# A change to a kernel

A Trainium2 kernel in raw Bass. Each change is traced through the code before it is run; then its result is given, and at the end why.

## The inputs

From the reference program:

~~~python
D_MODEL = 1024
BATCH = 1
SEQ = 512
DEPTH = 1
DEC_BATCH = 8
DEC_SEQ = 1
PAST_LEN = 4096
PAGE_SIZE = 128
D_RNN = D_MODEL
RG_BLOCKS = 16
RG_BW = D_RNN // RG_BLOCKS
CONV_W = 4
RG_C = 8.0
GLA_HEADS = 4
GLA_DK = D_MODEL // 2
GLA_DV = D_MODEL
GLA_DKH = GLA_DK // GLA_HEADS
GLA_DVH = GLA_DV // GLA_HEADS
GLA_RANK = 16
GLA_TAU = 16.0
GLA_CHUNK = 64
N_GROUPS = 4
EXP_PER_GROUP = 8
N_EXPERTS = N_GROUPS * EXP_PER_GROUP
D_EXPERT = 512
TOP_K = 2
MOE_BLOCK = 128
ALPHA = (2.0 * DEPTH) ** 0.25
BETA = (8.0 * DEPTH) ** -0.25
LN_EPS = 1e-5
RMS_EPS = 1e-6
N_IN = 2 * D_RNN + 2 * GLA_DK + 2 * GLA_DV + GLA_RANK + 2 * D_MODEL
kernel_name = 'hawk_gla_hiermoe_deepnorm_adaln_step'
F32 = jnp.float32
~~~

The reference program's inputs, by name, type and shape:

~~~text
x_prompt: float32 [1, 512, 1024]
x_sample: float32 [8, 1, 1024]
state_conv: float32 [1, 8, 3, 1024]
state_rglru: float32 [1, 8, 1024]
state_gla: float32 [1, 8, 4, 128, 256]
c_prompt: float32 [1, 1024]
c_sample: float32 [8, 1024]
w_mod: float32 [1, 1024, 6144]
b_mod: float32 [1, 6144]
w_in: float32 [1, 1024, 7184]
b_in: float32 [1, 7184]
conv_w: float32 [1, 4, 1024]
conv_b: float32 [1, 1024]
rg_wa: float32 [1, 16, 64, 64]
rg_ba: float32 [1, 1024]
rg_wx: float32 [1, 16, 64, 64]
rg_bx: float32 [1, 1024]
rg_lambda: float32 [1, 1024]
gla_wa2: float32 [1, 16, 512]
gla_ba: float32 [1, 512]
gla_norm_g: float32 [1, 256]
p_a: float32 [1, 1024, 1024]
p_b: float32 [1, 1024, 1024]
w_o: float32 [1, 1024, 1024]
ln1_g: float32 [1, 1024]
ln1_b: float32 [1, 1024]
w_grp: float32 [1, 1024, 4]
b_grp: float32 [1, 4]
w_exp: float32 [1, 1024, 32]
b_exp: float32 [1, 32]
we_gate: float32 [1, 32, 1024, 512]
we_up: float32 [1, 32, 1024, 512]
we_down: float32 [1, 32, 512, 1024]
ln2_g: float32 [1, 1024]
ln2_b: float32 [1, 1024]
~~~

## The kernel

This version passes the check below. Parts that the changes do not touch are left out, as marked.

~~~python
from contextlib import ExitStack
import concourse.bass as bass
from concourse import mybir
F32 = mybir.dt.float32
I32 = mybir.dt.int32
ACT = mybir.ActivationFunctionType
ALU = mybir.AluOpType
AX = mybir.AxisListType.X
P = 128
D = 1024
KD = D // P
T = 512
NS = 8
NT = T + NS
HALF = NT // 2
TILES = 5
ORDER = (4, 0, 1, 2, 3)
LAST_ORDER = (0, 1, 2, 3, 4)
# ... lines 19 to 22 left out
CH = 64
NCH = T // CH
RANK = 16
TAU = 16.0
NG = 4
EPG = 8
# ... lines 29 to 43 left out
LN_EPS = 1e-5
RMS_EPS = 1e-6
# ... lines 46 to 51 stand in the diff
R_CONVW = 41
R_CONVB = 45
# ... lines 54 to 56 left out
R_BIN = 49
R_MISC = 56
ROWS = 57
EARLY_MOD = 4
LATE_MOD = {("rx", 1): 4, ("rx", 3): 5, ("ry", 1): 6, ("ry", 3): 7, ("rx", 5): 8, ("rx", 7): 9, ("ry", 5): 10, ("ry", 7): 11}
def plan_jobs():
    jobs = [("pack", 0)] + [("xt", i) for i in range(TILES)] + [("modT", 0)]
# ... lines 64 to 72 left out
    jobs += [("qk", c) for c in range(8)] + [("al", 0)] + [("la", c) for c in range(HEADS)]
    for g in range(2):
        jobs += [("vs", g), ("v", 2 * g), ("v", 2 * g + 1)]
    jobs += [("kt", i) for i in range(4)]
    for n in range(NCH):
        jobs += [("ds", n), ("gg", n), ("os", n)]
    for c in range(4):
# ... lines 80 to 88 stand in the diff
            jobs.append(("lg", ORDER[p - 2]))
        jobs.append(("wo", ORDER[p]))
        if p >= 1:
            jobs.append(("ht", ORDER[p - 1]))
    jobs += [("lg", ORDER[3]), ("ht", ORDER[4]), ("lg", ORDER[4]), ("rk", 0), ("table", 0), ("plan", 0)]
    return jobs
# ... lines 95 to 102 stand in the diff
def ring_slot(t):
    if t == len(WTILES) - 1:
        return 2
    return (t + 1) % 2
def ring_plan():
    last, turns, plan = {}, {}, []
    for t in range(len(WTILES)):
# ... lines 110 to 114 left out
RING = ring_plan()
def build(nc, t, outs):
# ... lines 117 to 121 left out
    with ExitStack() as ctx:
        def sem(name):
            return ctx.enter_context(nc.semaphore(name))
        MEM = 53100
        mem = ctx.enter_context(nc.sbuf_tensor("mem", [P, MEM], F32))
        ps = ctx.enter_context(nc.psum_tensor("ps", [P, 8, 512], F32))
        def area(at, *shape):
            n = 1
            for s in shape:
                n *= s
            v = mem[:, at:at + n]
            if len(shape) == 2:
                v = v.rearrange("p (a b) -> p a b", b=shape[1])
            if len(shape) == 3:
                v = v.rearrange("p (a b c) -> p a b c", b=shape[1], c=shape[2])
            return v
        ring = [area(s * WT, KD, 512) for s in range(9)]
        B = 3 * WT
        hT = area(B, KD, NT)
        O = area(B + 4160, KD, NT)
        TB = B + 8320
# ... lines 143 to 147 left out
        G = area(6 * WT, KD, NT)
        A0 = 6 * WT + 6144
        A = area(A0, KD, NT)
        Q = area(A0 + 4160, KD, NT)
# ... lines 152 to 154 left out
        Z = area(Z0, KD, NT)
# ... lines 156 to 163 left out
        S = [area(Z0, HEADS, DVH), area(Z0 + 1040, HEADS, DVH)]
# ... lines 165 to 186 left out
        x_tok = area(X0, TILES, D)
# ... lines 188 to 201 left out
        def keep(*shape):
            n = 1
            for s in shape:
                n *= s
            v = area(small[0], *shape)
            small[0] += n
            assert small[0] <= MEM, small[0]
            return v
# ... lines 210 to 214 left out
        fp = keep(KD, ROWS)
# ... lines 216 to 228 left out
        mv = keep(4)
        wpair = keep(TILES, 2)
        fmv = keep(TILES, 4)
        xmv = fmv
        wa2 = area(2 * WT + 2048, 512)
        al = area(2 * WT + 2560, NT)
        scan_mask = area(2 * WT + 3080, NT)
# ... lines 236 to 241 stand in the diff
            for s in shape:
                n *= s
            v = area(rt[0], *shape)
            rt[0] += n
            assert rt[0] <= TB + 2944, rt[0] - TB
# ... lines 247 to 259 left out
        before = rtmp(TILES + 1, NE)
# ... lines 261 to 265 left out
        row = rtmp(3)
# ... lines 267 to 288 left out
        outrow = [area(TB + 2944, D), v_samp]
        job_done = sem("job_done")
        slot_free = [sem(f"slot_free{s}") for s in range(3)]
        w_in_slot = [sem(f"w_in_slot{s}") for s in range(3)]
# ... lines 293 to 299 stand in the diff
        mod_w_in = sem("mod_w_in")
        mod_ready = sem("mod_ready")
# ... lines 302 to 305 left out
        act_step = sem("act_step")
        dve_step = sem("dve_step")
# ... lines 308 to 323 left out
        ya_ready = sem("ya_ready")
# ... lines 325 to 341 left out
        o_done = sem("o_done")
        o_copied = sem("o_copied")
# ... lines 344 to 348 left out
        st_out = [sem(f"st_out{j}") for j in range(2)]
# ... lines 350 to 355 left out
        mod_back = sem("mod_back")
        g2_in = sem("g2_in")
# ... lines 358 to 363 stand in the diff
        lnp_in = sem("lnp_in")
        hf_ready = sem("hf_ready")
# ... lines 366 to 386 left out
        tr_done = pair("tr_done")
        acT_ready = pair("acT_ready")
# ... lines 389 to 398 stand in the diff
        sum_read = sem("sum_read")
        fin_q = sem("fin_q")
# ... lines 401 to 405 left out
        def rows(i):
            return P if i < 4 else NS
        def slot_banks(job):
            s = 2 * (INDEX[job] % 3)
            return ps[:, s:s + 2, :]
        def two_halves(job):
            return slot_banks(job)[:, :, 0:HALF]
        def halves(v):
            return v.rearrange("p (h n) -> p h n", h=2)
        def await_job(eng, job):
# ... lines 416 to 427 stand in the diff
                name, col = WTILES[n]
                s, before, _ = RING[n]
                if before is not None:
                    sp.wait_ge(w_used, before + 1)
                sp.dma_start(ring[s], t[name][0][:, col:col + 512].rearrange("(k p) n -> p k n", p=P))\
                  .then_inc(w_in_slot[s], 16)
            def load_late_mod(m):
                if m > EARLY_MOD:
                    sp.wait_ge(job_done, INDEX[("mod", m - 1)] + 1)
# ... lines 437 to 442 left out
            sp.dma_start(alpha_w[:], t["w_in"][0][:, 5120:5136].rearrange("(k p) n -> p k n", p=P)).then_inc(small_in, 16)
# ... lines 444 to 456 left out
            sp.wait_ge(job_done, INDEX[("pack", 0)] + 1)
            sp.dma_start(bias_v, t["b_in"][0:1, 3 * D:4 * D].to_broadcast([P, D])).then_inc(bias_in, 16)
            def load_state(b):
                if b >= 2:
                    sp.wait_ge(st_out[b % 2], 16 * (b // 2))
                    sp.wait_ge(job_done, INDEX[("os", b - 2)] + 1)
                else:
                    sp.wait_ge(job_done, INDEX[("kt", 3)] + 1)
# ... lines 465 to 470 left out
            sp.dma_start(vs_dram, v_samp[0:NS, :]).then_inc(vs_out, 16)
# ... lines 472 to 479 left out
            for b in range(NS):
                sp.wait_ge(st_ready, b + 1)
                if b + 1 < NS:
                    load_v(b + 1)
                sp.dma_start(new_gla_s[0, b].rearrange("h k v -> k h v"), st[b % 2]).then_inc(st_out[b % 2], 16)
                if b + 2 < NS:
                    load_state(b + 2)
                if b == 4:
# ... lines 488 to 507 stand in the diff
                if m < 2:
                    sp.dma_start(to, w.rearrange("o (p k) n -> p (o k) n", p=P)).then_inc(we_in[3 * slot + m], 16)
                else:
                    sp.dma_start(to.rearrange("p (h a) n -> p h (a n)", h=2),
                                 w.rearrange("o (h p c) n -> p (o h) (c n)", h=2, c=2)).then_inc(we_in[3 * slot + m], 16)
            def store_hf(p):
# ... lines 514 to 520 stand in the diff
            sp.wait_ge(outs_ready, 1)
            sp.dma_start(new_conv_p[0, 0], outrow[0][0:3, :]).then_inc(out_sem, 16)
# ... lines 523 to 528 left out
            sp.wait_ge(job_done, INDEX[("wo", ORDER[4])] + 1)
# ... lines 530 to 535 left out
            sp.wait_ge(job_done, INDEX[("lg", ORDER[4])] + 1)
# ... lines 537 to 545 left out
            with sp.Fori(1, NE // SLOTS + 1) as i:
                for j in range(SLOTS):
                    with sp.If(n > i * SLOTS + j):
                        e = sp.value_load(plan[0:1, bass.ds(i * SLOTS + (j + LD_EXPERT), 1)], min_val=0, max_val=NE - 1)
                        after = sp.value_load(plan[0:1, bass.ds(i * SLOTS + (j + LD_AFTER), 1)], min_val=0, max_val=NBLK)
# ... lines 551 to 557 stand in the diff
                sp.wait_ge(we_in[s], 16)
# ... lines 559 to 569 stand in the diff
                dst = y_prompt[0][i * P:i * P + r, :] if i < 4 else y_sample.rearrange("b o d -> (b o) d")
                sp.dma_start(dst, ft[i][0:r, :]).then_inc(out_sem, 16)
            sp.wait_ge(out_sem, 16 * (4 + TILES))
            sp.wait_ge(s_out, 16)
            for j in range(2):
                sp.wait_ge(st_out[j], 16 * (NS // 2))
        @block.gpsimd
        def _(pool):
            steps = [0]
            def link(ins):
                steps[0] += 1
                ins.then_inc(pool_step, 1)
                pool.wait_ge(pool_step, steps[0])
# ... lines 583 to 608 left out
            link(pool.memset(scan_mask[:, T:NT], 0.0))
            pool.sem_inc(consts, 1)
# ... lines 611 to 617 stand in the diff
            link(pool.iota(ii[:, 0:NE], pattern=[[1, NE]], base=-99, channel_multiplier=0))
            link(pool.tensor_copy(j32[:], ii[:, 0:NE]))
# ... lines 620 to 646 left out
                link(pool.memset(xg[j], 0.0))
            pool.wait_ge(idx_ready, 1)
# ... lines 649 to 655 stand in the diff
            for j in range(2):
                pool.tensor_copy(gidx[j], idx[:, j, 0:1]).then_inc(gidx_copied, 1)
# ... lines 658 to 661 left out
            pool.dma_start(g2s[0:NS, :], mod_dram[0:NS, 5 * D:6 * D]).then_inc(g2_in, 16)
# ... lines 663 to 668 left out
            def scatter(i, j):
                pool.wait_ge(moved[j], i * 16 + 16)
# ... lines 671 to 677 stand in the diff
                    yb[j], None, bounds_check=QT * PAIRS - 1, oob_is_err=False).then_inc(moved[j], 16)
            def two_blocks(i):
# ... lines 680 to 697 left out
        def _(sc):
            steps = [0]
            def link(ins):
                steps[0] += 1
                ins.then_inc(act_step, 1)
                sc.wait_ge(act_step, steps[0])
# ... lines 704 to 711 left out
            for r, m, src in packs:
                sc.dma_start(packrows[r:r + m, :], src).then_inc(pack_in, 16)
            for c0, m, src in ((0, 512, t["gla_ba"]), (512, 256, t["gla_norm_g"]), (768, RANK, b_in[:, 5120:5136])):
                sc.dma_start(packrows[R_MISC:R_MISC + 1, c0:c0 + m], src).then_inc(pack_in, 16)
# ... lines 716 to 721 left out
            await_job(sc, ("pack", 0))
            link(sc.activation(fp[:], slot_banks(("pack", 0))[:, 0, :].rearrange("p (k r) -> p k r", r=64)[:, :, 0:ROWS],
                               ACT.Copy))
            sc.sem_inc(slot_free[0], 1)
            sc.activation(cs[:], fp[:, :, R_C:R_C + 9], ACT.Silu).then_inc(cs_ready, 1)
            def copy_mod(m):
                await_job(sc, ("mod", m))
# ... lines 729 to 736 left out
                sc.sem_inc(freed(("mod", m)), 1)
            for i in range(TILES):
                if i == 0:
                    root_x(1, 2, 5)
                await_job(sc, ("xt", i))
                v = slot_banks(("xt", i)).rearrange("p h (k n) -> p (h k) n", k=4)[:, :, 0:rows(i)]
                sc.activation(hT[:, :, i * P:i * P + rows(i)], v, ACT.Copy).then_inc(freed(("xt", i)), 1)
            sc.wait_ge(early_done, 1)
            for g in range(2):
                sc.activation(mod_sb[0:9, g * 512:(g + 1) * 512], ps[32 * g:32 * g + 9, 6, :], ACT.Copy).then_inc(mod_ready, 1)
            sc.wait_ge(modT_ready, 1)
            sc.wait_ge(slot_free[INDEX[("xt", 4)] % 3], INDEX[("xt", 4)] // 3 + 1)
# ... lines 749 to 753 left out
            sc.activation(lam[:, 3, :], lam[:, 2, :], ACT.Ln, bias=1.0).then_inc(lam_a, 1)
# ... lines 755 to 757 left out
            for g in range(2):
                for c in range(4 * g, 4 * g + 4):
                    await_job(sc, ("rx", c))
                    link(sc.activation(halves(A[:, c, :]), two_halves(("rx", c)), ACT.Identity,
                                       bias=fp[:, c, R_BIN:R_BIN + 1]))
                    sc.sem_inc(freed(("rx", c)), 1)
# ... lines 764 to 768 left out
                for c in range(4 * g, 4 * g + 4):
                    await_job(sc, ("ry", c))
                    link(sc.activation(halves(O[:, c, :]), two_halves(("ry", c)), ACT.Gelu_apprx_tanh,
                                       bias=fp[:, c, R_BIN + 1:R_BIN + 2]))
                    sc.sem_inc(freed(("ry", c)), 1)
# ... lines 774 to 778 left out
                    if c >= 2:
                        sc.wait_ge(ya_ready, c - 1)
                    for name, job, row in (("r", "ra", R_BA), ("i", "ri", R_BX)):
                        await_job(sc, (job, c))
                        link(sc.activation(halves(rg[name][c % 2]), two_halves((job, c)), ACT.Sigmoid,
                                           bias=fp[:, c, row:row + 1]))
                        sc.sem_inc(freed((job, c)), 1)
# ... lines 786 to 790 left out
            for c in range(8):
                await_job(sc, ("qk", c))
                sc.activation(halves(Q[:, c, :]), two_halves(("qk", c)), ACT.Identity,
                              bias=fp[:, c, R_BIN + 2:R_BIN + 3]).then_inc(freed(("qk", c)), 1)
            await_job(sc, ("al", 0))
            link(sc.activation(halves(al[0:RANK, :]), two_halves(("al", 0))[0:RANK], ACT.Identity,
                               bias=fp[0:RANK, 6, R_MISC:R_MISC + 1]))
            sc.sem_inc(freed(("al", 0)), 1)
            sc.sem_inc(al_ready, 1)
            sc.wait_ge(ya_ready, KD)
            for c in range(HEADS):
                await_job(sc, ("la", c))
                sc.activation(halves(L[:, c, :]), two_halves(("la", c)), ACT.Identity,
                              bias=fp[:, c, R_MISC:R_MISC + 1]).then_inc(freed(("la", c)), 1)
            sc.wait_ge(nabs_ready, 1)
            link(sc.activation(EX[:], EX[:], ACT.Exp))
            sc.activation(EX[:], EX[:], ACT.Ln, bias=1.0).then_inc(log_ready, 1)
# ... lines 808 to 812 left out
            for i in range(4):
                await_job(sc, ("kt", i))
                ins = sc.activation(kout_tok[:, i, :], slot_banks(("kt", i))[:, 0, :], ACT.Copy)
                ins.then_inc(freed(("kt", i)), 1)
            sc.sem_inc(kt_ready, 1)
            def gate(c):
                await_job(sc, ("gg", c))
                sc.activation(halves(G[:, c, :]), two_halves(("gg", c)), ACT.Silu, bias=fp[:, c, R_BIN + 4:R_BIN + 5])\
                  .then_inc(freed(("gg", c)), 1)
            sc.wait_ge(mod_out, 16)
            for n in range(NCH):
                gate(n)
                sc.wait_ge(o_done, n + 1)
# ... lines 826 to 828 left out
                sc.activation(o_tok[:, n, :], ps[:, 7, :], ACT.Copy).then_inc(o_copied, 1)
            sc.wait_ge(os_added, NCH)
# ... lines 831 to 840 left out
            def merge_gate(job, c):
                dst, row = (Z, 5) if job == "ga" else (Q, 6)
                await_job(sc, (job, c))
                link(sc.activation(halves(dst[:, c, :]), two_halves((job, c)), ACT.Sigmoid,
                                   bias=fp[:, c, R_BIN + row:R_BIN + row + 1]))
                sc.sem_inc(freed((job, c)), 1)
                sc.sem_inc(sig_ready, 1)
            sc.wait_ge(o_copied, NCH)
# ... lines 849 to 851 left out
            merge_gate("ga", 0)
            normalise_two(1)
            merge_gate("ga", 1)
            normalise_two(2)
# ... lines 856 to 871 stand in the diff
                if g < 3:
                    ins.then_inc(mix_ready, 1)
# ... lines 874 to 876 left out
            sc.sem_inc(freed(("wo", 4)), 1)
            for p, i in enumerate(ORDER):
                for k in range(2):
                    sc.wait_ge(rstd_q, 2 + 2 * p + k + 1)
                    sc.activation(mv[0:rows(i), 2:3], mv[0:rows(i), 1:2], ACT.Sqrt).then_inc(rstd_a, 1)
                await_job(sc, ("ht", i))
                if p >= 2:
                    await_job(sc, ("lg", ORDER[p - 2]))
                v = slot_banks(("ht", i)).rearrange("p h (k n) -> p (h k) n", k=4)[:, :, 0:rows(i)]
                link(sc.activation(hfT[p % 2][:, :, 0:rows(i)], v, ACT.Copy))
                sc.sem_inc(freed(("ht", i)), 1)
# ... lines 888 to 901 left out
            def two_blocks(i):
                for j in range(2):
                    with sc.If(n > i * 2 + j):
                        sc.wait_ge(gu_done, i * 2 + (j + 3))
                        sc.wait_ge(act_ready[j], i + 1)
                        sc.activation(sg[j][64:128, :], ps[0:64, 2 + j, 0:QD], ACT.Silu).then_inc(sg_ready[j], 1)
# ... lines 908 to 912 left out
                        sc.activation(acT[j].rearrange("p c h s -> p (c h s)"), ps[:, 6 + j, 0:P], ACT.Copy)\
                          .then_inc(acT_ready[j], 1)
            with sc.Fori(0, NBLK // 2 // RUN) as run:
# ... lines 916 to 922 stand in the diff
                    for k in range(2):
                        sc.activation(share[p][k][0:r, 0:r], ident[0:r, 0:r], ACT.Copy, scale=wpair[0:r, i, k:k + 1])\
                          .then_inc(share_ready, 1)
            for p, i in enumerate(LAST_ORDER):
                r = rows(i)
# ... lines 928 to 930 left out
        def _(v):
            steps = [0]
            def link(ins):
                steps[0] += 1
                ins.then_inc(dve_step, 1)
                v.wait_ge(dve_step, steps[0])
# ... lines 937 to 943 left out
            def layer_rstd(r, answer):
                roots[0] += 1
                v.wait_ge(answer, roots[0])
# ... lines 947 to 953 stand in the diff
                link(v.tensor_scalar_add(xmv[0:r, i, 1:2], xmv[0:r, i, 1:2], LN_EPS))
            def x_normal(i):
                r = rows(i)
                if i >= 2:
                    await_job(v, ("xt", i - 2))
                link(v.tensor_scalar(xn[i % 2][0:r, :], x_tok[0:r, i, :], xmv[0:r, i, 0:1], xmv[0:r, i, 3:4],
# ... lines 960 to 978 left out
            for g in range(2, 4):
                v.tensor_copy(mod_sb[0:9, g * 512:(g + 1) * 512], ps[32 * g:32 * g + 9, 6, :]).then_inc(mod_ready, 1)
            await_job(v, ("modT", 0))
# ... lines 982 to 984 left out
            v.sem_inc(freed(("modT", 0)), 1)
            v.sem_inc(modT_ready, 1)
            v.wait_ge(slot_free[INDEX[("xt", 4)] % 3], INDEX[("xt", 4)] // 3 + 1)
# ... lines 988 to 1000 left out
            def conv(c):
                v.wait_ge(rx_ready, c + 1)
                if c >= 2:
                    await_job(v, ("ri", c - 2))
# ... lines 1005 to 1014 left out
            def recur(c):
# ... lines 1016 to 1030 left out
                v.sem_inc(ya_ready, 1)
# ... lines 1032 to 1036 left out
            v.wait_ge(freed(("la", 3)), INDEX[("la", 3)] // 3 + 1)
            v.wait_ge(freed(("la", 2)), INDEX[("la", 2)] // 3 + 1)
            v.wait_ge(freed(("la", 1)), INDEX[("la", 1)] // 3 + 1)
# ... lines 1040 to 1055 left out
            def take_v(j):
                await_job(v, ("v", j))
# ... lines 1058 to 1060 left out
                v.sem_inc(freed(("v", j)), 1)
                v.sem_inc(v_ready, 1)
            def take_v_samples(g):
                await_job(v, ("vs", g))
# ... lines 1065 to 1068 left out
                v.sem_inc(freed(("vs", g)), 1)
# ... lines 1070 to 1087 left out
            def add_samples(n):
                await_job(v, ("os", n))
                link(v.tensor_tensor(o_samp, o_samp, slot_banks(("os", n))[:, 0, 0:DVH], ALU.add))
                v.sem_inc(freed(("os", n)), 1)
                v.sem_inc(os_added, 1)
            for n in range(NCH):
                q = 64 * (n % 2)
                v.wait_ge(at_done, n + 1)
                if n >= 2:
                    v.wait_ge(o_done, n - 1)
# ... lines 1098 to 1106 left out
                await_job(v, ("ds", n))
                if n >= 1:
                    v.wait_ge(o_done, n)
# ... lines 1110 to 1117 left out
                v.sem_inc(freed(("ds", n)), 1)
# ... lines 1119 to 1134 left out
            def gate_outputs(m):
                await_job(v, ("ot", m))
                for d in range(2):
                    if m < 4:
                        o = slot_banks(("ot", m))[:, d, :].rearrange("p (h i) -> p h i", h=HEADS)
                        g = G[:, d:KD:2, P * m:P * m + P]
                    else:
                        o = slot_banks(("ot", m))[:, d, 0:P].rearrange("p (h i) -> p h i", h=HEADS)[:, :, 0:NS]
                        g = G[:, d:KD:2, T:NT]
                    link(v.scalar_tensor_tensor(g, o, fp[:, 4 + d, R_MISC:R_MISC + 1], g, ALU.mult, ALU.mult))
# ... lines 1145 to 1166 stand in the diff
            def modvec(k, i):
                if k == 3:
                    return g2b if i < 4 else g2s[0:NS, :]
                return bc[:, k, :] if i < 4 else mod_s[0:NS, k, :]
            def add_route_bias(i):
                r = rows(i)
                await_job(v, ("lg", i))
# ... lines 1174 to 1176 left out
                v.sem_inc(freed(("lg", i)), 1)
            v.wait_ge(lnp_in, 32)
            for p, i in enumerate(ORDER):
# ... lines 1180 to 1186 left out
                else:
                    await_job(v, ("wo", i))
                    link(v.tensor_tensor(uh, slot_banks(("wo", i))[0:r], modvec(0, i).rearrange("p (h n) -> p h n", h=2),
                                         ALU.mult))
                    v.sem_inc(freed(("wo", i)), 1)
# ... lines 1192 to 1201 left out
                if p >= 2:
                    v.wait_ge(hf_out[p % 2], 16 * (p // 2))
                    await_job(v, ("ht", ORDER[p - 2]))
# ... lines 1205 to 1231 left out
            for i in range(TILES):
                gb = g_eq[:, i, :].unsqueeze(2).to_broadcast([P, NG, EPG])
# ... lines 1234 to 1251 left out
            await_job(v, ("rk", 0))
# ... lines 1253 to 1296 left out
            await_job(v, ("table", 0))
# ... lines 1298 to 1303 left out
            await_job(v, ("plan", 0))
# ... lines 1305 to 1312 left out
            def take_result(i, j):
                v.wait_ge(dn_done, i * 2 + (j + 3))
                v.wait_ge(moved[j], i * 16 + 16)
                v.tensor_copy(yb[j], ps[:, 4 + j, 0:QD]).then_inc(y_ready[j], 1)
# ... lines 1317 to 1334 left out
            for k in range(2):
                v.tensor_scalar_mul(share[0][k], ident, wpair[:, LAST_ORDER[0], k:k + 1]).then_inc(first_share, 1)
# ... lines 1337 to 1363 left out
        def _(pe):
            def start(job):
                n = INDEX[job]
                if n >= 3:
                    pe.wait_ge(slot_free[n % 3], n // 3)
                return slot_banks(job)
            def done(ins):
                ins.then_inc(job_done, 1)
            tiles = [0]
            def weight_tile():
                s, _, turn = RING[tiles[0]]
                tiles[0] += 1
                pe.wait_ge(w_in_slot[s], 16 * turn)
                return ring[s]
            def tile_used():
                pe.sem_inc(w_used, 1)
# ... lines 1380 to 1386 left out
            def project(job, w, col, m, src):
                out = start(job)
                for h in range(2):
                    ins = project_half(out, h, w, col, m, src)
                done(ins)
# ... lines 1392 to 1446 left out
            def last_of_tile(job):
                pe.wait_ge(job_done, INDEX[job] + 1)
                tile_used()
# ... lines 1450 to 1515 left out
            for n in range(NCH):
                q, tile = 64 * (n % 2), n // 2
                cols = slice(n * CH, (n + 1) * CH)
# ... lines 1519 to 1532 left out
                gate = start(("gg", n))
                project_half(gate, 0, w, (n % 4) * P, P, hT)
                pe.wait_ge(attm_ready, n + 1)
                if n >= 1:
                    pe.wait_ge(s_ready, n)
                    pe.wait_ge(o_copied, n)
# ... lines 1539 to 1548 left out
                ins.then_inc(o_done, 1)
# ... lines 1550 to 1560 left out
            def turn_outputs(m):
                pe.wait_ge(on_ready, min(8 * m + 8, 8 * 4) // 2 + (1 if m == 4 else 0))
                out = start(("ot", m))
                for d in range(2):
                    if m == 4:
                        ins = pe.transpose(out[:, d, 0:P], o_samp[:, d * P:d * P + P], ident[:])
                        continue
                    to = out[:, d, :].rearrange("p (h n i) -> p h n i", h=HEADS, n=2)
                    for n in range(2):
                        for h in range(2):
# ... lines 1571 to 1591 stand in the diff
                    ins = pe.transpose(out[0:m, k // 4, (k % 4) * P:(k % 4 + 1) * P], src[:, k, :], ident[:])
                done(ins)
            def turn_hf(p):
                i = ORDER[p]
                r = rows(i)
# ... lines 1597 to 1602 left out
            def logits(p):
                i = ORDER[p]
                r = rows(i)
                pe.wait_ge(hfT_ready, p + 1)
                out = start(("lg", i))
                for k in range(KD):
# ... lines 1609 to 1615 stand in the diff
                out = start(("wo", i))
                if i == 4:
                    for k in range(KD):
                        for g in range(4):
                            ins = pe.matmul(out[32 * g:32 * g + NS, 0, 0:256], Z[:, k, T:NT],
# ... lines 1621 to 1651 left out
            for k in range(3):
                ins = pe.matmul(out[0:1, 0, k * NBLK:(k + 1) * NBLK], plan_f[:, k:k + 1], ident[:, 0:NBLK],
# ... lines 1654 to 1660 stand in the diff
            def gate_up(j, slot):
                for k in range(KD):
                    for q in range(QT):
                        w = ring[UNITS[slot][q // 2]]
                        ins = pe.matmul(ps[CAP * q:CAP * q + CAP, 2 + j, 0:QD], xT[j][:, k, :],
# ... lines 1666 to 1684 left out
            def finish(i, j):
# ... lines 1686 to 1689 left out
                for slot in range(SLOTS):
                    with pe.If(lies == slot):
                        pe.wait_ge(we_in[3 * slot + 2], key // SLOT_KEYS * 16)
                        down(j, slot)
            def start_block(i, j):
# ... lines 1695 to 1698 left out
                for slot in range(SLOTS):
                    with pe.If(lies == slot):
                        for m in range(2):
                            pe.wait_ge(we_in[3 * slot + m], key // SLOT_KEYS * 16)
                        gate_up(j, slot)
                pe.wait_ge(xg_in[1 - j], i * 16 + 16 * (1 + j))
                pe.wait_ge(xT_ready[1 - j], i + (1 + j))
                transpose_rows(1 - j)
# ... lines 1707 to 1713 stand in the diff
                                       ident[0:64, 0:64])
                ins.then_inc(tr_done[j], 1)
# ... lines 1716 to 1735 left out
            with pe.If(last[0] > last[1]):
                finish(last[0] - 1, 0)
# ... lines 1738 to 1744 stand in the diff
                    for k in range(2):
                        ins = pe.matmul(ps[0:r, 2 * (p % 4) + h, :], share[p][k][0:r, 0:r], yp[i][0:r, k, 512 * h:512 * h + 512],
                                        start=(k == 0), stop=(k == 1))
                    ins.then_inc(sum_done, 1)
_INS = ["x_prompt", "x_sample", "state_conv", "state_rglru", "state_gla", "c_prompt", "c_sample", "w_mod", "b_mod",
        "w_in", "b_in", "conv_w", "conv_b", "rg_wa", "rg_ba", "rg_wx", "rg_bx", "rg_lambda", "gla_wa2", "gla_ba",
# ... lines 1751 to 1768 left out
~~~

## The check

Each version is built for the chip and then run in the instruction-level simulator with its race detector on. The run must end, and the outputs must be finite and agree with the reference within bounds. A version can fail by a data race, a semaphore race, a deadlock, NaN or inf, wrong values, a read of memory that it has not written, or a refusal by the build. The simulator fills memory that was never written with NaN and refuses most reads of bytes that still belong to an earlier tile.

## Change 1, to the kernel above

~~~diff
--- before.py
+++ after.py
@@ -46,6 +46,11 @@
 BIG = 1e30
 MAX = 3.4e38
 WT = KD * 512
+MERGE = (("ga", 1), ("gb", 0), ("gb", 1), ("pa", 0), ("pa", 1), ("pb", 0), ("pb", 1))
+PRODUCTS = 7
+ONE, SIX, FIVE, SEVEN, TWO, THREE, FOUR = range(1, PRODUCTS + 1)
+AFTER_PA = PRODUCTS * 5
+AFTER_PB = PRODUCTS * 7
 R_C = 0
 R_CONVST = 9
 R_H0 = 33
@@ -80,9 +85,7 @@
         jobs.append(("ga", c))
         if c:
             jobs.append(("ot", c - 1))
-    jobs += [("pa", 0), ("ot", 3), ("pa", 1), ("ot", 4), ("pa", 2), ("pa", 3)]
-    for a, b, g in (("ga", "pa", 1), ("gb", "pb", 0), ("gb", "pb", 1)):
-        jobs += [(a, c) for c in range(4 * g, 4 * g + 4)] + [(b, c) for c in range(4 * g, 4 * g + 4)]
+    jobs += [("ot", 3), ("ot", 4)]
     jobs += [("rlT", 0), ("hlT", 0)]
     for p in range(TILES):
         if p >= 2:
@@ -95,8 +98,8 @@
 JOBS = plan_jobs()
 INDEX = {job: n for n, job in enumerate(JOBS)}
 WTILES = ([("w_in", c) for c in (0, 1024, 512, 1536, 2048, 2560, 3072, 3584, 4096, 4608)]
-          + [("w_in", 5136), ("p_a", 0), ("w_in", 5136 + 512), ("p_a", 512)]
-          + [("w_in", 6160), ("p_b", 0), ("w_in", 6160 + 512), ("p_b", 512)]
+          + [("w_in", 5136), ("w_in", 5136 + 512), ("w_in", 6160), ("w_in", 6160 + 512)]
+          + [("p_a", 0), ("p_a", 512), ("p_b", 0), ("p_b", 512)]
           + [("w_o", 0), ("w_o", 512)])
 MOD_TILES = 0
 EARLY = 512 * EARLY_MOD
@@ -236,6 +239,11 @@
         v_samp = keep(D)
         g2s = v_samp
         q_base = keep(1)
+        lhs_sum = [area(B + 4160 + 1024 * j, 4, 256) for j in range(4)]
+        rhs_sum = [area(TB + 1040 * j, 4, HALF) for j in range(3)] + [keep(4, HALF)]
+        u2 = keep(2, HALF)
+        c22 = area(TB + 3120, 2, HALF)
+        part = v_samp[:, 0:2 * HALF].rearrange("p (j n) -> p j n", j=2)
         rt = [TB]
         def rtmp(*shape):
             n = 1
@@ -293,7 +301,7 @@
         w_used = sem("w_used")
         rows_clear = sem("rows_clear")
         pack_in = sem("pack_in")
-        x_in = [sem(f"x_in{i}") for i in range(TILES)]
+        rows_in = [sem(f"rows_in{i}") for i in range(TILES)]
         early_in = [sem(f"early_in{k}") for k in range(KD)]
         early_done = sem("early_done")
         bmod_in = sem("bmod_in")
@@ -358,6 +366,12 @@
         yb_ready = sem("yb_ready")
         sig_ready = sem("sig_ready")
         z_ready = sem("z_ready")
+        product_done = sem("product_done")
+        sums_ready = sem("sums_ready")
+        p1_copied = sem("p1_copied")
+        p_taken = sem("p_taken")
+        c11_taken = sem("c11_taken")
+        c_taken = sem("c_taken")
         s_out = sem("s_out")
         mix_ready = sem("mix_ready")
         outs_ready = sem("outs_ready")
@@ -389,10 +403,7 @@
         dn_done = sem("dn_done")
         y_ready = pair("y_ready")
         started = sem("started")
-        pe_turns = sem("pe_turns")
-        pool_turns = sem("pool_turns")
-        sp_turns = sem("sp_turns")
-        yp_in = [sem(f"yp_in{i}") for i in range(TILES)]
+        turned = sem("turned")
         first_share = sem("first_share")
         share_ready = sem("share_ready")
         sum_done = sem("sum_done")
@@ -416,12 +427,18 @@
             eng.wait_ge(job_done, INDEX[job] + 1)
         def freed(job):
             return slot_free[INDEX[job] % 3]
+        def product_bank(b):
+            return ps[:, 2 * b:2 * b + 2, 0:HALF]
+        def merged(s):
+            name, g = MERGE[s]
+            return (Z if name in ("ga", "pa") else Q), 4 * g
+        EARLY_T, LATE_T = slice(0, HALF), slice(HALF, NT)
         block = ctx.enter_context(nc.Block())
         @block.sync
         def _(sp):
             for i in range(4):
-                sp.dma_start(x_tok[:, i, :], t["x_prompt"][0, i * P:(i + 1) * P, :]).then_inc(x_in[i], 16)
-            sp.dma_start(x_tok[0:NS, 4, :], t["x_sample"].rearrange("b o d -> (b o) d")).then_inc(x_in[4], 16)
+                sp.dma_start(x_tok[:, i, :], t["x_prompt"][0, i * P:(i + 1) * P, :]).then_inc(rows_in[i], 16)
+            sp.dma_start(x_tok[0:NS, 4, :], t["x_sample"].rearrange("b o d -> (b o) d")).then_inc(rows_in[4], 16)
             for k in range(KD):
                 sp.dma_start(early_w[k], t["w_mod"][0, k * P:(k + 1) * P, 0:EARLY]).then_inc(early_in[k], 16)
             def load_tile(n):
@@ -488,20 +505,18 @@
                     load_tile(MOD_TILES + 10)
             sp.wait_ge(s_ready, NCH)
             sp.dma_start(new_gla_p[0, 0].rearrange("h k v -> k h v"), S[NCH % 2]).then_inc(s_out, 16)
-            load_tile(MOD_TILES + 11)
-            load_tile(MOD_TILES + 12)
-            load_tile(MOD_TILES + 13)
-            load_tile(MOD_TILES + 14)
-            sp.wait_ge(job_done, INDEX[("pa", 7)] + 1)
+            for n in range(11, 17):
+                load_tile(n)
+            sp.wait_ge(o_done, NCH)
+            load_tile(len(WTILES) - 1)
+            load_tile(17)
+            sp.wait_ge(product_done, AFTER_PA)
             sp.dma_start(bc.rearrange("p v d -> p (v d)"), mod_dram[8:9, 2 * D:5 * D].to_broadcast([P, 3 * D]))\
               .then_inc(mod_back, 16)
             sp.wait_ge(yb_ready, 2 * TILES)
             for v, name in enumerate(("ln1_g", "ln1_b")):
                 sp.dma_start(lnp[:, v, :], t[name][0:1, :].to_broadcast([P, D])).then_inc(lnp_in, 16)
-            sp.wait_ge(o_done, NCH)
-            load_tile(len(WTILES) - 1)
-            for n in range(MOD_TILES + 15, len(WTILES) - 1):
-                load_tile(n)
+            load_tile(18)
             def load_expert(slot, m, e):
                 w = t[("we_gate", "we_up", "we_down")[m]][0, bass.ds(e, 1) if not isinstance(e, int) else slice(e, e + 1)]
                 to = ring[UNITS[slot][m]]
@@ -514,7 +529,7 @@
                 i = ORDER[p]
                 sp.wait_ge(hf_ready, p + 1)
                 sp.dma_start(hf_dram[i * P:i * P + rows(i), :], hf[p % 2][0:rows(i), :]).then_inc(hf_out[p % 2], 16)
-            sp.wait_ge(job_done, INDEX[("pb", 7)] + 1)
+            sp.wait_ge(product_done, AFTER_PB)
             sp.dma_start(mod_s[0:NS].rearrange("p v d -> p (v d)"), mod_dram[0:NS, 2 * D:5 * D]).then_inc(mod_back, 16)
             for m in range(3):
                 load_expert(0, m, 0)
@@ -551,7 +566,7 @@
                         for m in range(3):
                             if m != 1:
                                 sp.wait_ge(gu_done if m == 0 else dn_done, after + 2)
-                                sp.sem_inc(sp_turns, 1)
+                                sp.sem_inc(turned, 1)
                             sp.wait_ge(we_in[3 * j + m], i * 16)
                             load_expert(j, m, e)
             for s in range(3 * SLOTS):
@@ -559,11 +574,11 @@
             for j, at in ((0, N_EVEN), (1, N_ODD)):
                 m = sp.value_load(plan[0:1, at:at + 1], min_val=0, max_val=NBLK // 2)
                 sp.wait_ge(moved[j], m * 16 + 16)
-                sp.sem_inc(sp_turns, 1)
+                sp.sem_inc(turned, 1)
             for i in LAST_ORDER:
                 r = rows(i)
                 sp.dma_start(yp[i][0:r], pair_dram[2 * P * i:2 * P * i + 2 * r, :].rearrange("(p k) d -> p k d", k=2))\
-                  .then_inc(yp_in[i], 16)
+                  .then_inc(rows_in[i], 16)
             for p, i in enumerate(LAST_ORDER):
                 sp.wait_ge(y_out_ready, p + 1)
                 r = rows(i)
@@ -611,7 +626,7 @@
             pool.wait_ge(mod_out, 16)
             link(pool.memset(area(GE, 1128 + DVH), 0.0))
             pool.sem_inc(qz_clear, 1)
-            pool.wait_ge(yb_ready, 2 * TILES)
+            pool.wait_ge(z_ready, 2)
             ii = iota_i.bitcast(I32)
             link(pool.iota(ii[:, 0:NG], pattern=[[1, NG]], base=-99, channel_multiplier=0))
             link(pool.tensor_copy(j4[:], ii[:, 0:NG]))
@@ -649,7 +664,7 @@
             for j in range(2):
                 pool.wait_ge(hf_out[j], 16 * (3 - j))
             def gather(j):
-                pool.sem_inc(pool_turns, 1)
+                pool.sem_inc(turned, 1)
                 pool.indirect_dma_start(xg[j], None, hf_dram.rearrange("t (q d) -> (t q) d", q=QT),
                                         bass.IndirectOffsetOnAxis(ap=gidx[j][:, 0:1], axis=0),
                                         bounds_check=QT * NT - 1, oob_is_err=False).then_inc(xg_in[j], 16)
@@ -671,7 +686,7 @@
                 pool.tensor_copy(sidx[j], column(i * 2 + j, 1)).then_inc(sidx_copied, 1)
                 pool.wait_ge(sidx_copied, i * 2 + (j + 1))
                 pool.wait_ge(y_ready[j], i + 2)
-                pool.sem_inc(pool_turns, 1)
+                pool.sem_inc(turned, 1)
                 pool.indirect_dma_start(
                     pair_dram.rearrange("t (q d) -> (t q) d", q=QT),
                     bass.IndirectOffsetOnAxis(ap=sidx[j][:, 0:1], axis=0),
@@ -856,16 +871,35 @@
             merge_gate("ga", 2)
             normalise_two(3)
             normalise_rows(o_samp, 2 * NCH).then_inc(on_ready, 1)
-            for c in range(3, 8):
-                merge_gate("ga", c)
-            for c in range(8):
-                merge_gate("gb", c)
+            merge_gate("ga", 3)
+            for s in range(len(MERGE)):
+                sc.wait_ge(product_done, PRODUCTS * s + ONE)
+                if s:
+                    sc.wait_ge(c_taken, 2 * s)
+                sc.activation(u2, product_bank(0), ACT.Copy).then_inc(p1_copied, 1)
+                if MERGE[s][0] not in ("ga", "gb"):
+                    continue
+                dst, c0 = merged(s)
+                row = R_BIN + (5 if MERGE[s][0] == "ga" else 6)
+                bias = [fp[:, c, row:row + 1] for c in range(c0, c0 + 4)]
+                sc.wait_ge(product_done, PRODUCTS * s + TWO)
+                for j in range(2):
+                    ins = sc.activation(dst[:, c0 + j, EARLY_T], product_bank(0)[:, j, :], ACT.Sigmoid, bias=bias[j])
+                ins.then_inc(c11_taken, 1)
+                sc.wait_ge(c_taken, 2 * s + 1)
+                for j in range(2):
+                    sc.activation(dst[:, c0 + j, LATE_T], dst[:, c0 + j, LATE_T], ACT.Sigmoid, bias=bias[j])
+                sc.wait_ge(c_taken, 2 * s + 2)
+                for j in range(2, 4):
+                    ins = sc.activation(dst[:, c0 + j, :], dst[:, c0 + j, :], ACT.Sigmoid, bias=bias[j])
+                link(ins)
+                sc.sem_inc(sig_ready, 4)
+            sc.wait_ge(z_ready, 2)
             for k, (job, m) in enumerate((("rlT", 11), ("hlT", 9))):
                 await_job(sc, (job, 0))
                 link(sc.activation(outrow[k][0:m, :].rearrange("p (h n) -> p h n", h=2), slot_banks((job, 0))[0:m], ACT.Copy))
                 sc.sem_inc(freed((job, 0)), 1)
                 sc.sem_inc(outs_ready, 1)
-            sc.wait_ge(z_ready, KD)
             await_job(sc, ("wo", 4))
             for g in range(4):
                 ins = sc.activation(lt[0:NS, g * 256:(g + 1) * 256], slot_banks(("wo", 4))[32 * g:32 * g + NS, 0, 0:256], ACT.Copy)
@@ -916,7 +950,7 @@
                 with sc.If(n > run * (2 * RUN)):
                     with sc.Fori(0, RUN) as step:
                         two_blocks(run * RUN + step)
-            sc.wait_ge(yp_in[LAST_ORDER[0]], 16)
+            sc.wait_ge(rows_in[LAST_ORDER[0]], 32)
             for p, i in enumerate(LAST_ORDER):
                 r = rows(i)
                 if p:
@@ -947,7 +981,7 @@
                 link(v.reciprocal(mv[0:r, 3:4], mv[0:r, 2:3]))
             def x_stats(i):
                 r = rows(i)
-                v.wait_ge(x_in[i], 16)
+                v.wait_ge(rows_in[i], 16)
                 for h in range(2):
                     link(v.bn_stats(stats[0:r, h, :], x_tok[0:r, i, 512 * h:512 * h + 512]))
                 link(v.bn_aggr(xmv[0:r, i, 0:2], stats[0:r].rearrange("p a b -> p (a b)")))
@@ -1145,22 +1179,103 @@
                     v.sem_inc(yb_ready, 1)
                 v.sem_inc(freed(("ot", m)), 1)
             v.wait_ge(freed(("gg", 7)), INDEX[("gg", 7)] // 3 + 1)
+            SOURCE = {"ga": hT, "gb": hT, "pa": A, "pb": G}
+            def lhs_quarters(s):
+                slot, _, turn = RING[11 + s]
+                v.wait_ge(w_in_slot[slot], 16 * turn)
+                w = ring[slot]
+                return w[:, 0:4, 0:256], w[:, 4:8, 0:256], w[:, 0:4, 256:512], w[:, 4:8, 256:512]
+            def rhs_quarters(s):
+                x = SOURCE[MERGE[s][0]]
+                return x[:, 0:4, EARLY_T], x[:, 0:4, LATE_T], x[:, 4:8, EARLY_T], x[:, 4:8, LATE_T]
+            def turns_source(s):
+                return s == 0 or SOURCE[MERGE[s][0]] is not SOURCE[MERGE[s - 1][0]]
+            def near_sums(s):
+                if s:
+                    v.wait_ge(product_done, PRODUCTS * (s - 1) + SEVEN)
+                l11, l12, l21, l22 = lhs_quarters(s)
+                link(v.tensor_tensor(lhs_sum[0], l21, l22, ALU.add))
+                link(v.tensor_tensor(lhs_sum[1], lhs_sum[0], l11, ALU.subtract))
+                if turns_source(s):
+                    r11, r12, r21, r22 = rhs_quarters(s)
+                    link(v.tensor_tensor(rhs_sum[0], r12, r11, ALU.subtract))
+                    link(v.tensor_tensor(rhs_sum[1], r22, rhs_sum[0], ALU.subtract))
+                v.sem_inc(sums_ready, 1)
+                link(v.tensor_tensor(lhs_sum[2], l11, l21, ALU.subtract))
+                if turns_source(s):
+                    link(v.tensor_tensor(rhs_sum[2], r22, r12, ALU.subtract))
+            def far_sums(s):
+                if s:
+                    v.wait_ge(product_done, PRODUCTS * (s - 1) + THREE)
+                l11, l12, l21, l22 = lhs_quarters(s)
+                link(v.tensor_tensor(lhs_sum[3], l12, lhs_sum[1], ALU.subtract))
+                if turns_source(s):
+                    if s:
+                        v.wait_ge(product_done, PRODUCTS * (s - 1) + FOUR)
+                    r11, r12, r21, r22 = rhs_quarters(s)
+                    link(v.tensor_tensor(rhs_sum[3], r21, rhs_sum[1], ALU.subtract))
+                v.sem_inc(sums_ready, 1)
+            def take_product(s, n):
+                v.wait_ge(product_done, PRODUCTS * s + n)
+            def merge_tile(s):
+                gate = MERGE[s][0] in ("ga", "gb")
+                dst, c0 = merged(s)
+                low, high = slice(c0, c0 + 2), slice(c0 + 2, c0 + 4)
+                corner = dst[:, high, LATE_T] if gate else c22
+                def weigh(rows, cols, value):
+                    link(v.tensor_tensor(dst[:, rows, cols], dst[:, rows, cols], value, ALU.mult))
+                def join(rows, cols):
+                    if MERGE[s][0] == "pb":
+                        link(v.tensor_tensor(Z[:, rows, cols], Z[:, rows, cols], Q[:, rows, cols], ALU.add))
+                v.wait_ge(p1_copied, s + 1)
+                take_product(s, SIX)
+                link(v.tensor_tensor(u2, u2, product_bank(1), ALU.add))
+                take_product(s, FIVE)
+                link(v.tensor_tensor(corner, u2, product_bank(2), ALU.add))
+                v.sem_inc(p_taken, 1)
+                take_product(s, SEVEN)
+                link(v.tensor_tensor(corner, corner, product_bank(3), ALU.add))
+                v.sem_inc(p_taken, 1)
+                if not gate:
+                    v.wait_ge(sig_ready, c0 + (4 if MERGE[s][0] == "pa" else 12))
+                    weigh(high, LATE_T, c22)
+                    join(high, LATE_T)
+                if s + 1 < len(MERGE):
+                    near_sums(s + 1)
+                if not gate:
+                    take_product(s, TWO)
+                    weigh(low, EARLY_T, product_bank(0))
+                    v.sem_inc(c11_taken, 1)
+                    join(low, EARLY_T)
+                take_product(s, THREE)
+                late = dst[:, low, LATE_T] if gate else part
+                link(v.tensor_tensor(late, u2, product_bank(2), ALU.add))
+                v.sem_inc(c_taken, 1)
+                if not gate:
+                    weigh(low, LATE_T, part)
+                    join(low, LATE_T)
+                take_product(s, FOUR)
+                early = dst[:, high, EARLY_T] if gate else part
+                link(v.tensor_tensor(early, u2, product_bank(3), ALU.add))
+                v.sem_inc(c_taken, 1)
+                if not gate:
+                    weigh(high, EARLY_T, part)
+                    join(high, EARLY_T)
+                if s + 1 < len(MERGE):
+                    far_sums(s + 1)
             for m in range(3):
                 gate_outputs(m)
-            for c in range(KD):
-                v.wait_ge(sig_ready, c + 1)
-                await_job(v, ("pa", c))
-                link(v.tensor_tensor(halves(Z[:, c, :]), halves(Z[:, c, :]), two_halves(("pa", c)), ALU.mult))
-                v.sem_inc(freed(("pa", c)), 1)
-                if c < 2:
-                    gate_outputs(3 + c)
-            for c in range(KD):
-                v.wait_ge(sig_ready, KD + c + 1)
-                await_job(v, ("pb", c))
-                link(v.tensor_tensor(halves(Q[:, c, :]), halves(Q[:, c, :]), two_halves(("pb", c)), ALU.mult))
-                v.sem_inc(freed(("pb", c)), 1)
-                link(v.tensor_tensor(Z[:, c, :], Z[:, c, :], Q[:, c, :], ALU.add))
-                v.sem_inc(z_ready, 1)
+            for j in range(2):
+                v.wait_ge(st_out[j], 16 * (NS // 2))
+            await_job(v, ("ot", 3))
+            near_sums(0)
+            far_sums(0)
+            gate_outputs(3)
+            gate_outputs(4)
+            for s in range(len(MERGE)):
+                merge_tile(s)
+                if s >= 5:
+                    v.sem_inc(z_ready, 1)
             v.wait_ge(mod_back, 32)
             link(v.tensor_scalar_add(bc[:, 2, :], bc[:, 2, :], 1.0))
             link(v.tensor_scalar_add(mod_s[0:NS, 2, :], mod_s[0:NS, 2, :], 1.0))
@@ -1571,21 +1686,59 @@
                             ins = pe.transpose(to[:, 2 * h:2 * h + 2, n, :],
                                                o_tok[:, 2 * m + n, DVH * h + P * d:DVH * h + P * d + P], ident[:])
                 done(ins)
-            for a, b, src, ready in (("ga", "pa", A, ya_ready), ("gb", "pb", G, yb_ready)):
-                for g in range(2):
-                    w = weight_tile()
-                    for c in range(4 * g, 4 * g + 4):
-                        project((a, c), w, (c % 4) * P, P, hT)
-                        if a == "ga" and 1 <= c < 4:
-                            turn_outputs(c - 1)
-                    last_of_tile((a, 4 * g + 3))
-                    w = weight_tile()
-                    pe.wait_ge(ready, KD if a == "ga" else 2 * TILES)
-                    for c in range(4 * g, 4 * g + 4):
-                        project((b, c), w, (c % 4) * P, P, src)
-                        if a == "ga" and c < 2:
-                            turn_outputs(3 + c)
-                    last_of_tile((b, 4 * g + 3))
+            w = weight_tile()
+            for c in range(4):
+                project(("ga", c), w, c * P, P, hT)
+                if c:
+                    turn_outputs(c - 1)
+            last_of_tile(("ga", 3))
+            turn_outputs(3)
+            turn_outputs(4)
+            def product(b, lhs, rhs, opens):
+                for j in range(2):
+                    for k in range(4):
+                        ins = pe.matmul(product_bank(b)[:, j, :], lhs[:, k, j * P:(j + 1) * P], rhs[:, k, :],
+                                        start=(opens and k == 0), stop=(k == 3), skip_group_check=not opens)
+                ins.then_inc(product_done, 1)
+            def jobs_in_slot(s):
+                return sum(1 for n in range(INDEX[("rlT", 0)]) if n % 3 == s)
+            for s in range(len(MERGE)):
+                x = {"ga": hT, "gb": hT, "pa": A, "pb": G}[MERGE[s][0]]
+                w = weight_tile()
+                if MERGE[s] == ("pa", 0):
+                    pe.wait_ge(ya_ready, KD)
+                if MERGE[s] == ("pb", 0):
+                    pe.wait_ge(yb_ready, 2 * TILES)
+                if s:
+                    pe.wait_ge(c11_taken, s)
+                else:
+                    pe.wait_ge(slot_free[0], jobs_in_slot(0))
+                product(0, w[:, 0:4, 0:256], x[:, 0:4, EARLY_T], True)
+                if s == 0:
+                    pe.wait_ge(slot_free[1], jobs_in_slot(1))
+                pe.wait_ge(sums_ready, 2 * s + 1)
+                product(1, lhs_sum[1], rhs_sum[1], True)
+                if s:
+                    pe.wait_ge(c_taken, 2 * s - 1)
+                else:
+                    pe.wait_ge(slot_free[2], jobs_in_slot(2))
+                product(2, lhs_sum[0], rhs_sum[0], True)
+                if s:
+                    pe.wait_ge(c_taken, 2 * s)
+                else:
+                    pe.wait_ge(o_copied, NCH)
+                pe.wait_ge(sums_ready, 2 * s + 2)
+                product(3, lhs_sum[2], rhs_sum[2], True)
+                pe.wait_ge(p1_copied, s + 1)
+                product(0, w[:, 4:8, 0:256], x[:, 4:8, EARLY_T], False)
+                pe.wait_ge(p_taken, 2 * s + 1)
+                product(2, lhs_sum[3], x[:, 4:8, LATE_T], False)
+                pe.wait_ge(p_taken, 2 * s + 2)
+                product(3, w[:, 4:8, 256:512], rhs_sum[3], False)
+                pe.wait_ge(product_done, PRODUCTS * (s + 1))
+                tile_used()
+            pe.wait_ge(c11_taken, len(MERGE))
+            pe.wait_ge(c_taken, 2 * len(MERGE) - 1)
             for job, src, m in (("rlT", rl, 11), ("hlT", hl, 9)):
                 out = start((job, 0))
                 for k in range(KD):
@@ -1609,7 +1762,7 @@
                     ins = pe.matmul(out[0:r, 0, 0:NG + NE], hfT[p % 2][:, k, 0:r], route_w[:, k, :],
                                     start=(k == 0), stop=(k == KD - 1))
                 done(ins)
-            pe.wait_ge(z_ready, KD)
+            pe.wait_ge(z_ready, 2)
             wo = [weight_tile(), weight_tile()]
             for p, i in enumerate(ORDER):
                 r = rows(i)
@@ -1654,7 +1807,7 @@
                                 start=True, stop=True)
             done(ins)
             def transpose_rows(j):
-                pe.sem_inc(pe_turns, 1)
+                pe.sem_inc(turned, 1)
                 for c in range(2):
                     ins = pe.transpose(ps[:, j, c * P:(c + 1) * P], xg[j][:, c * P:(c + 1) * P], ident[:])
                 ins.then_inc(xt_done[j], 1)
@@ -1707,7 +1860,7 @@
             def turn_act(i, j):
                 pe.wait_ge(act_ready[j], i + 2)
                 pe.wait_ge(acT_ready[j], i + 1)
-                pe.sem_inc(pe_turns, 1)
+                pe.sem_inc(turned, 1)
                 for c in range(2):
                     ins = pe.transpose(ps[:, 6 + j, c * 64:(c + 1) * 64],
                                        act[j][0:64, :].rearrange("s (p c) -> s c p", c=2)[:, c, :],
@@ -1738,7 +1891,7 @@
             for p, i in enumerate(LAST_ORDER):
                 r = rows(i)
                 pe.wait_ge(share_ready if p else first_share, 2 * p if p else 2)
-                pe.wait_ge(yp_in[i], 16)
+                pe.wait_ge(rows_in[i], 32)
                 if p >= 4:
                     pe.wait_ge(sum_read, p - 3)
                 for h in range(2):
~~~

### Trace

1. Hunks in order.
- Constants: `MERGE` (7 tiles), `PRODUCTS`, product numbers, `AFTER_PA` = 35, `AFTER_PB` = 49.
- Jobs: pa, gb, pb and ga 4 to 7 leave `JOBS`; `WTILES` is reordered.
- Buffers: `lhs_sum` in O, `rhs_sum` and `c22` in TB, `u2` and one `rhs_sum` by `keep`, `part` in `v_samp`.
- Semaphores: `rows_in` replaces `x_in` and `yp_in`; `turned` replaces three; six are new.
- Helpers `product_bank` and `merged`.
- Sync: load order and two new thresholds. Pool: `z_ready` replaces `yb_ready`.
- Scalar: copies of product one, then sigmoids. Vector: sums and merges. PE: seven products per tile, banks 0 to 7.

2. Does the algebra hold? With out = lhsT.T @ rhs, `w[:, 4:8, 0:256]` is A12 and `w[:, 0:4, 256:512]` is A21, as `lhs_quarters` orders them. The sums are S1 = A21+A22, S2 = S1-A11, S3 = A11-A21, S4 = A12-S2; T1 = B12-B11, T2 = B22-T1, T3 = B22-B12, and `rhs_sum[3]` = B21-T2. Bank pair 0 holds P1, later P1+P2 = C11. `u2` is P1+P6. Pair 2 holds P5, then P5+P3; pair 3 holds P7, then P7+P4. C22 = u2+P5+P7, each product taken before its own pair grows; C12 = u2+P5+P3; C21 = u2+P7+P4, and the reversed T4 makes that plus sign right. The product numbering 1..7 follows PE issue order ONE, SIX, FIVE, SEVEN, TWO, THREE, FOUR. The values are right.

3. PSUM flags. `start=(opens and k == 0)`: j = 0 and 1 lie in separate banks, since `product_bank(b)` takes banks 2b and 2b+1, so one group's clear cannot reach the other. The Trainium skill's PSUM page says that a matmul without first_mm adds where the bit is set. P2, P3 and P4 write exactly the columns P1, P5 and P7 set, with no start in between. Accumulation is sound; 260 fp32 fit a bank.

4. Bank reuse, s = 0. PE waits `slot_free[0..2]` at `jobs_in_slot`, the count of all jobs before `rlT`. Each job frees once, as `start` needs n//3. Pair 3 waits `o_copied` NCH. P2 waits `p1_copied` 1; P3 waits `p_taken` 1; P4 waits `p_taken` 2.
   Middle, s = 3: `product(0)` waits `c11_taken` 3, pair 2 `c_taken` 5, which is THREE of s = 2, pair 3 `c_taken` 6. Pair 1's previous reader is `u2 += product_bank(1)`, linked before `near_sums(3)`, whose `sums_ready` 7 PE awaits.
   After s = 6: `c11_taken` 7 and `c_taken` 13 precede `rlT`. Each reader finishes before its bank is written.

5. Can `c11_taken` be met by the wrong engine? Scalar gives counts 1 to 3, Vector 4 to 7. Vector's first increment follows TWO of s = 3, and PE starts s = 3 only after `c11_taken` 3. The order is forced.

6. Sum buffers. `near_sums(s)` rewrites lhs 0..2 and rhs 0..2 after SEVEN of s-1, the last PE read of them. `lhs_sum[3]` waits THREE, `rhs_sum[3]` waits FOUR. `turns_source` is true at s = 0, 3, 5; hT, A and G sums persist between. Sizes: lhs 4096 of O's 4160 floats; rhs 3120 plus `c22` 520 = 3640, and G begins at TB+3968.

7. Who else holds those bytes? `rtmp` starts at TB and `outrow[0]` at TB+2944. Pool's iota now waits `z_ready` 2, and Scalar waits `z_ready` 2 before filling `outrow`; both follow the last join. Vector waits `st_out` 64 in both and `("ot", 3)` before `near_sums(0)`, so stored states and the token outputs are finished. Does `o_samp`, read by the later `ot 4`, overlap? Its address line is left out, as are those of `lnp` and `bc`, so these stay unconfirmed; the printed lines show no clash. The `keep` growth is guarded by its assert, and the starting total cannot be formed.

8. Weights. Tile 10 is ga 0; 11+s gives ga 1, gb, gb, pa, pa, pb, pb, matching `MERGE`; 18 and 19 are `w_o`. Sync loads 11..16, 19, 17, then bc after 35, then 18. Tile 17 needs tile 15 used, at s = 4; 35 is also the end of s = 4; 18 needs 16, at s = 5. `near_sums(s+1)` needs tile 12+s, hence tile 10+s used, which is s-1 finished. No cycle. Vector's last read of a tile precedes `sums_ready` 2s+2, which PE awaits before it can call `tile_used`.

9. Cycle across engines at s to s+1. Vector's `far_sums(s+1)` needs FOUR of s at most, already taken. PE's pair 3 at s+1 needs `sums_ready` 2s+4. Scalar's next copy needs `c_taken` 2s+2. Vector's `p1_copied` s+2 follows Scalar's sigmoids, which need only TWO of s and `c_taken`, both already given. Start: `ot 4` reuses the slot of `ga 3`, freed by Scalar's `merge_gate("ga", 3)`; `ga 3` reuses that of `ot 0`. It moves.

10. Gate ordering. `u2` is overwritten after `c_taken` 2s, after its last Vector read. `sig_ready` is 4 from the single gates, then 8, 12, 16; pa waits 4 and 8, pb 12 and 16. Sigmoids before the last in a group carry no increment; is that enough? The Trainium skill calls the ScalarE queue strict FIFO but does not explicitly state completion order, so some doubt remains. The `c_taken`-guarded in-place reads are ordered. Vector's first write into Z follows `p1_copied`, after Scalar has already been writing Z, so Scalar's own earlier waits carry over.

11. `AFTER_PA` covers all PE reads of A; Vector's A sums precede that count. `AFTER_PB` covers G and the sums. Vector still works on Q chunks 4 to 7 then, as the old code could after `pb 7`; chunks 4 to 7 start at 6·WT+12384, past ring 8's end at 6·WT+12288.

12. `rows_in` counts 16 for x, 32 for `yp`; the `yp` loads come at the end, long after x was used. `turned` has increments from several engines but no printed wait. Semaphores: seven new, eight gone, so the limit is no nearer. Each Vector operation has at most one PSUM input.

13. The riskiest new access is P3's accumulation into pair 2 while Vector reads P5; `pe.wait_ge(p_taken, 2 * s + 1)` closes it. Unseen buffer addresses and the uncounted sigmoids carry the remaining risk. The forecast is a pass.

Verdict before the run: it passes the check (chance of passing: 76 in 100).

### Result

The version passed the check. It also gave the right result on a Trainium2 chip.

## Why change 1 passed

A near version failed with a data race:

~~~text
RaceCondition: Single-core race (core 0)
WRITE(mem) without proper synchronization with prior op READ(mem) which is DVE instruction #441, but this WRITE is only synchronized with DVE instructions through #437.
Prior Instruction I-2723 : DVE TensorTensor out=[dt.float32@mem_set+38000:[[53100, 128], [520, 2], [1, 260]]] in=[dt.float32@mem_set+38000:[[53100, 128], [520, 2], [1, 260]], dt.float32@mem_set+50402:[[53100, 128], [1, 520]]] op=AluOpType.mult  update:S[dve_step]++1
[cut]
~~~

From that version to this one:

~~~diff
--- before.py
+++ after.py
@@ -895,4 +895,5 @@
                 link(ins)
                 sc.sem_inc(sig_ready, 4)
+            sc.wait_ge(z_ready, 2)
             for k, (job, m) in enumerate((("rlT", 11), ("hlT", 9))):
                 await_job(sc, (job, 0))
@@ -900,5 +901,4 @@
                 sc.sem_inc(freed((job, 0)), 1)
                 sc.sem_inc(outs_ready, 1)
-            sc.wait_ge(z_ready, 2)
             await_job(sc, ("wo", 4))
             for g in range(4):
~~~

It could most easily have broken at `v_samp`, which serves as `part` in the last merge tile and as `outrow[1]` for the `hlT` copy. Scalar's `sc.wait_ge(z_ready, 2)` ahead of the `rlT`/`hlT` loop keeps it right: Vector raises `z_ready` to 2 only after `merge_tile(6)`, whose last operations are all linked.

The near version waited only after that loop. There the copies were held only by `await_job`. PE gates `rlT` and `hlT` on `c11_taken` 7 and `c_taken` 13, and `c_taken` 13 follows the THREE addition into `part`.

The message's reader writes mem+38000. Q starts at 34880, so this is `Q[:, 6:8, EARLY_T]`: `weigh(high, EARLY_T, part)` of the last `pb` tile, with `part` at 50402. Counting from that THREE addition as #437 come weigh, join, the FOUR addition, then this weigh as #441, which matches the message. The writer is cut off; likely it is Scalar's copy into `outrow[1]`.

The deciding rule comes from code and message: a bank-release count does not cover later reads of SBUF scratch that the released bank's consumer will overwrite. The near version on a chip: not run.

The trace in hindsight. The forecast was right. Step 7 decided it: "Scalar waits `z_ready` 2 before filling `outrow`", although it did not say that `part` and `outrow[1]` are both `v_samp`; step 13 ranked the P3 accumulation as riskiest instead. Step 7 left the addresses of `o_samp`, `lnp` and `bc` open, being left out; step 10 left ScalarE completion order open. The simulator pass settles both for its race detector, and the chip run gave the right result.

To carry over. When a change lends a staging buffer's bytes to scratch, check that the staging write waits for the last scratch read, and not merely for the count that frees the PSUM bank.
